# A change to a kernel

A Trainium2 kernel in raw Bass. Each change is traced through the code before it is run; then its result is given, and at the end why.

## The inputs

From the reference program:

~~~python
D_MODEL = 1024
BATCH = 1
SEQ = 256
DEPTH = 2
HEAD_DIM = 64
N_MIX_HEADS = 12
SWA_KV_HEADS = 3
SWA_WINDOW = 128
DIL_GROUPS = ((128, 1), (512, 4), (2048, 16))
DIL_HEADS = 4
MAX_DIL = 16
N_MEM = 256
MEM_HEADS = 4
BLOCK = 128
N_BUCKETS = 32
MAX_DISTANCE = 2048
D_FF = 3584
N_EXPERTS = 8
TOP_K = 2
EPS = 1e-5
NEG = -1e30
SWA_IN = N_MIX_HEADS * HEAD_DIM + 2 * SWA_KV_HEADS * HEAD_DIM + MEM_HEADS * HEAD_DIM
DIL_IN = len(DIL_GROUPS) * 3 * DIL_HEADS * HEAD_DIM + MEM_HEADS * HEAD_DIM
SWA_CAT = N_MIX_HEADS * HEAD_DIM + MEM_HEADS * HEAD_DIM
DIL_CAT = DIL_HEADS * HEAD_DIM + MEM_HEADS * HEAD_DIM
kernel_name = "hybrid_swa_sink_dilated_moe_trunk"
_drawn_inputs = setup_inputs
def setup_inputs(seed: int = 0) -> dict:
    key = jax.random.key(seed)
    ks = iter(jax.random.split(key, 32))
    f32 = jnp.float32
    n_even, n_odd = (DEPTH + 1) // 2, DEPTH // 2
    def nrm(shape, scale):
        return jax.random.normal(next(ks), shape, f32) * scale
    def gain(shape):
        return 1.0 + nrm(shape, 0.02)
    d = D_MODEL
    return {
        "x": nrm((BATCH, SEQ, d), 1.0),
        "mem": nrm((BATCH, N_MEM, d), 1.0),
        "rel_bias_table": nrm((N_BUCKETS, N_MIX_HEADS), 0.2),
        "mem_norm": gain((d,)),
        "norm_mix": gain((DEPTH, d)),
        "norm_ffn": gain((DEPTH, d)),
        "final_norm": gain((d,)),
        "swa_w_in": nrm((n_even, d, SWA_IN), d ** -0.5),
        "swa_sinks": nrm((n_even, N_MIX_HEADS), 0.5),
        "swa_w_mem_kv": nrm((n_even, d, 2 * MEM_HEADS * HEAD_DIM), d ** -0.5),
        "swa_w_out": nrm((n_even, SWA_CAT, d), SWA_CAT ** -0.5),
        "dil_w_in": nrm((n_odd, d, DIL_IN), d ** -0.5),
        "dil_w_mem_kv": nrm((n_odd, d, 2 * MEM_HEADS * HEAD_DIM), d ** -0.5),
        "dil_w_out": nrm((n_odd, DIL_CAT, d), DIL_CAT ** -0.5),
        "ffn_gate": nrm((n_even, d, D_FF), d ** -0.5),
        "ffn_up": nrm((n_even, d, D_FF), d ** -0.5),
        "ffn_down": nrm((n_even, D_FF, d), D_FF ** -0.5),
        "router": nrm((n_odd, d, N_EXPERTS), d ** -0.5),
        "moe_gate": nrm((n_odd, N_EXPERTS, d, D_FF), d ** -0.5),
        "moe_up": nrm((n_odd, N_EXPERTS, d, D_FF), d ** -0.5),
        "moe_down": nrm((n_odd, N_EXPERTS, D_FF, d), D_FF ** -0.5),
    }
def setup_inputs(seed=0):
    import zlib
    import numpy as np
    out = dict(_drawn_inputs(seed))
    spreads = {}
    factors = {'mem_norm': 6.672,
     'norm_mix': 5.164,
     'final_norm': 7.513,
     'swa_sinks': 6.37,
     'norm_ffn': 3.579}
    for name, (base, spread) in spreads.items():
        noise = np.random.default_rng([zlib.crc32(name.encode()), seed]).standard_normal(out[name].shape)
        drawn = base * np.exp(spread * noise) if base else spread * noise
        out[name] = __import__('jax').numpy.asarray(drawn.astype(out[name].dtype))
    for name, factor in factors.items():
        out[name] = (out[name] * factor).astype(out[name].dtype)
    return out
~~~

## The kernel

This version passes the check below. Parts that the changes do not touch are left out, as marked.

~~~python
from contextlib import ExitStack
import numpy as np
import concourse.bass as bass
from concourse import mybir
F32 = mybir.dt.float32
F32R = mybir.dt.float32r
I32 = mybir.dt.int32
ACT = mybir.ActivationFunctionType
ALU = mybir.AluOpType
AX = mybir.AxisListType
P = 128
D = 1024
SEQ = 256
TILES = SEQ // P
KT = D // P
DFF = 3584
FCH = 512
STEPS = DFF // FCH
FT = FCH // P
NE = 8
HD = 64
NH = 12
MH = 4
ITEMS = NH + MH
# ... lines 25 to 27 left out
RAW = 6
HIS = 4
LOS = 3
UNIT = 2048
SWA_IN = 1408
DIL_IN = 2560
HALF = P // 2
PAIRS = NE // 2
COLS = 2 * NE
RLEN = 3 * P
CHUNKS = (
    [("mk0", 512, 8, 0), ("mk1", 512, 8, 0)]
    + [("si", min(512, SWA_IN - o), 8, o) for o in range(0, SWA_IN, 512)]
    + [("so", 512, 8, o) for o in range(0, D, 512)]
    + [("di", 512, 8, o) for o in range(0, DIL_IN, 512)]
    + [("do", 512, 4, o) for o in range(0, D, 512)]
)
FFN_UNITS = STEPS * 6
PAIR_UNITS = 2 * FFN_UNITS
ROUNDS = PAIR_UNITS // RAW
def plan_units():
    first, n, ffn = [], 0, None
    for name, _, rows, _ in CHUNKS:
        if name == "di" and ffn is None:
            ffn, n = n, n + FFN_UNITS
        first.append(n)
        n += rows // 4
# ... lines 55 to 60 stand in the diff
TR0 = [sum(TR_BANKS[:i]) for i in range(len(TR_BANKS) + 1)]
T_MEM, T_MIX0, T_CAT0, T_FFN0, T_MIX1, T_CAT1, T_ROUTE = range(7)
# ... lines 63 to 89 left out
        layer, g = (0, 0) if n == 0 else (1, n - 1)
# ... lines 91 to 98 left out
    e, _, cols = w.shape
# ... lines 100 to 112 left out
def free(ap, *dims):
    return bass.AP(ap.tensor, ap.offset, [list(ap.ap[0])] + [list(d) for d in dims])
def trunk(nc, x, mem, rel_bias_table, mem_norm, norm_mix, norm_ffn, final_norm, swa_w_in, swa_sinks,
# ... lines 116 to 127 left out
    with ctx:
        def sb(name, shape, dt=F32, scope=ctx):
            return scope.enter_context(nc.sbuf_tensor(name, shape, dt))
        def sem(name):
            return ctx.enter_context(nc.semaphore(name))
        raw = sb("raw", [P, RAW, UNIT])
        whi = sb("whi", [P, HIS, UNIT], F32R)
        wlo = sb("wlo", [P, LOS, UNIT], F32R)
        h = sb("h", [P, TILES, D])
# ... lines 137 to 146 stand in the diff
        yhi_b = sb("yhi_b", [P, D], F32R)
# ... lines 148 to 150 left out
        ident, anti, before, ones, iota1 = (mats[:, i * P:(i + 1) * P] for i in range(5))
# ... lines 152 to 157 left out
        with ExitStack() as mix:
            proj = sb("proj", [P, TILES, DIL_IN], scope=mix)
            bias = sb("bias", [P, NH, SEQ], scope=mix)
            probs = sb("probs", [P, 3, 512], scope=mix)
            oraw = sb("oraw", [P, TILES, ITEMS, HD], scope=mix)
            sm = sb("sm", [P, 512], scope=mix)
        with ExitStack() as glu:
# ... lines 165 to 168 left out
            nhi = sb("nhi", [P, TILES, D], F32R, scope=glu)
            nlo = sb("nlo", [P, TILES, D], F32R, scope=glu)
# ... lines 171 to 177 stand in the diff
            low_sums = sb("low_sums", [P, FCH], F32R, scope=glu)
            rt = sb("rt", [P, 728], scope=glu)
            rw = sb("rw", [P, KT, NE], scope=glu)
            pos = sb("pos", [P, TILES, COLS], scope=glu)
# ... lines 182 to 191 left out
        ps = ctx.enter_context(nc.psum_tensor("ps", [P, 8, 512], F32))
# ... lines 193 to 199 left out
        eps_set, warm_set = sem("eps_set"), sem("warm_set")
        raw_full = [sem(f"raw_full{i}") for i in range(RAW)]
        hi_ready, lo_ready, units_done = sem("hi_ready"), sem("lo_ready"), sem("units_done")
        table_one, rows_mm, rows_sb, rows_out, bias_in = (
            sem("table_one"), sem("rows_mm"), sem("rows_sb"), sem("rows_out"), sem("bias_in"))
        sq_done, std_done, rstd_done, hn_done = sem("sq_done"), sem("std_done"), sem("rstd_done"), sem("hn_done")
        tr_done, xhi_ready, xlo_ready = sem("tr_done"), sem("xhi_ready"), sem("xlo_ready")
        chunk_done, ev_act, ev_dve, y0_done = sem("chunk_done"), sem("ev_act"), sem("ev_dve"), sem("y0_done")
        qkT_done, qk_ready, s_done, nmr_done, nm_ready = (
# ... lines 209 to 215 stand in the diff
        zero_set, ffn_added = sem("zero_set"), sem("ffn_added")
        xtf_ready, logit_done, top_in, top_exp, rank_in, rank_done, comb_ready, table_ready = (
# ... lines 218 to 225 stand in the diff
        silu_b, act_b, turned_b, thi_b, tlo_b = sem("silu_b"), sem("act_b"), sem("turned_b"), sem("thi_b"), sem("tlo_b")
        pairs_ready, y_half = sem("pairs_ready"), sem("y_half")
        yhi_ready, ylo_ready, sc_done, h_added = sem("yhi_ready"), sem("ylo_ready"), sem("sc_done"), sem("h_added")
        part_sq, part_ms = sem("part_sq"), sem("part_ms")
# ... lines 230 to 238 left out
        def kv(layer, i, t, col):
            src = proj[:, t, col:col + HD] if i < NH else memkv[:, layer, t, col:col + HD]
# ... lines 241 to 255 stand in the diff
        def token_banks(op, t):
            n = TR_BANKS[op] // TILES
            return [(t * n + i, i) for i in range(n)]
        def part(x3, half, t):
# ... lines 260 to 268 left out
        def small_t(part):
            return thi[:, :, P + HALF * part:P + HALF * (part + 1)]
        def small_turned():
# ... lines 272 to 279 stand in the diff
            col = 768 - CHUNKS[C_SI + 1][3]
# ... lines 281 to 393 left out
        def _(act):
# ... lines 395 to 402 left out
            def cut_upto(n):
                while nxt[0] < n:
                    cut(nxt[0], 0)
                    nxt[0] += 1
# ... lines 407 to 441 left out
            def chunk_out(c, dst):
                k = source_norm(c)
                cut_upto(FIRST[c] + CHUNKS[c][2] // 4 + 2)
                act.wait_ge(rstd_done, 2 * k + 1)
                act.wait_ge(chunk_done, c + 1)
                if c == C_SI + 1:
                    act.activation(*keys_twice(0), ACT.Copy, scale=rstd[:, 2 * k:2 * k + 1])
                act.activation(dst, ps[:, chunk_bank(c, 0), 0:CHUNKS[c][1]], ACT.Copy, scale=rstd[:, 2 * k:2 * k + 1])\
                    .then_inc(ev_act, 1)
            def attention(layer):
                base = ITEMS * layer
                for n in range(ITEMS + 1):
                    if n < ITEMS and n % 2 == 0:
                        pair = (base + n) // 2
# ... lines 456 to 461 stand in the diff
                        act.wait_ge(nm_ready, base + i + 1)
# ... lines 463 to 508 left out
            act.wait_ge(units_done, FIRST[C_SI])
            xT_hi(T_MIX0, 0)
            for layer in range(2):
                act.wait_ge(rows_mm, layer + 1)
                act.activation(rows[:, layer, :], ps[0:NH, 4 + layer, 0:RLEN], ACT.Copy, scale=8.0).then_inc(rows_sb, 1)
            chunk_out(1, memkv[:, 1, 0, :])
# ... lines 515 to 522 stand in the diff
                xT_hi(T_CAT0, t)
# ... lines 524 to 528 left out
            for t in range(TILES):
                act.wait_ge(ev_dve, DVE_EV[C_SO + 1] - 1 + t)
# ... lines 531 to 562 left out
            for t in range(TILES):
# ... lines 564 to 571 stand in the diff
            xT_hi(T_CAT1, 1)
            preload(ACT.Sqrt)
            def route_root(t):
                act.wait_ge(ev_dve, DVE_EV[-1] - 2 + 2 * t)
# ... lines 576 to 591 left out
            cut_upto(MOE0 + 3)
# ... lines 593 to 603 stand in the diff
                act.activation(gate[:, :], ps[:, B_GATE, 0:2], ACT.Copy).then_inc(put_now, 1)
            def y_hi(odd, b):
                dst = (yhi, yhi_b)[odd]
                act.activation(dst[:, b * 512:(b + 1) * 512], ps[:, B_Y[odd][b], :], ACT.Copy, scale=gate[:, odd:odd + 1])\
                    .then_inc(yhi_ready, 1)
            def large_silu(pair, s, unit):
                act.wait_ge(units_done, unit)
                act.activation(silu[:, 0, :], ps[:, B_GA, :], ACT.Silu).then_inc(silu_a, 1)
# ... lines 612 to 615 left out
            def low_sums_of(part, unit):
                act.wait_ge(units_done, unit)
                act.activation(low_sums[:, :], ps[:, (B_UB, B_GB)[part], :], ACT.Copy).then_inc(low_out, 1)
            def small_silu(pair, s):
                act.wait_ge(folded, STEPS * pair + s + 1)
                act.activation(silu[:, 1, :], ps[:, B_GB, :], ACT.Silu).then_inc(silu_b, 1)
# ... lines 622 to 633 stand in the diff
                    for b in range(2):
# ... lines 635 to 666 left out
                if final:
# ... lines 668 to 677 stand in the diff
            with act.Fori(0, middle) as k:
# ... lines 679 to 681 left out
            act.wait_ge(units_done, pair_unit(middle + 1, PAIR_UNITS - 3))
# ... lines 683 to 700 left out
        def _(dve):
# ... lines 702 to 713 left out
            def cut_upto(n):
                while nxt[0] < n:
                    cut(nxt[0], 0)
                    nxt[0] += 1
# ... lines 718 to 722 left out
            def gained(k, t, src, signal, value):
                dve.wait_ge(signal, value)
                wait_gain(k)
                dve.tensor_tensor(hn[:, t, :], src[:, t, :], gain[:, k % 2, :], ALU.mult).then_inc(hn_done, 1)
# ... lines 727 to 729 left out
            def norm(k, t, src):
                root(k, t)
                dve.wait_ge(rstd_done, 2 * k + t + 1)
# ... lines 733 to 740 stand in the diff
            def mem_lo(half):
                dve.wait_ge(mem_gain_ready, 1)
                for t in range(TILES):
                    b = 2 * t + half
                    dve.wait_ge(xhi_ready, TILES * half + t + 1)
                    for j in range(4):
                        kt = 4 * half + j
                        cols = slice(t * P, (t + 1) * P)
# ... lines 749 to 752 left out
            def chunk_out(c, dst):
                k = source_norm(c)
                own = rstd[:, 2 * k + 1:2 * k + 2]
                cut_upto(FIRST[c] + CHUNKS[c][2] // 4 + 2)
                dve.wait_ge(rstd_done, 2 * k + 2)
                dve.wait_ge(units_done, FIRST[c] + CHUNKS[c][2] // 4)
                if c == C_SI + 1:
                    dve.tensor_scalar(*keys_twice(1), own, None, ALU.mult)
                dve.tensor_scalar(dst, ps[:, chunk_bank(c, 1), 0:CHUNKS[c][1]], own, None, ALU.mult).then_inc(ev_dve, 1)
# ... lines 762 to 772 left out
            def attention(layer, factors, weights):
                base = ITEMS * layer
                for n in range(1, ITEMS + 3):
                    i = n - 1
                    if i < ITEMS:
# ... lines 778 to 792 left out
                            last.then_inc(nmr_done, 1)
# ... lines 794 to 799 stand in the diff
                        wait(dve, o_done, base + i - 1)
                        w = 384 if i < NH else 512
                        dve.tensor_copy(probsT[:, i % 2, 0:w], ps[:, 1 + (base + i) % 2, 0:w]).then_inc(pT_ready, 1)
                    if n in (7, 11, 15):
                        g = (n - 7) // 4
                        dve.wait_ge(o_done, 4 * (4 * layer + g + 1))
                        dve.tensor_copy(oraw[:, :, 4 * g:4 * g + 4, :].rearrange("p q i d -> p q (i d)"),
# ... lines 807 to 813 stand in the diff
                dve.tensor_tensor(dst.rearrange("p (i d) -> p i d", i=MH),
                                  ps[:, 7, t * SEQ:(t + 1) * SEQ].rearrange("p (i d) -> p i d", i=MH),
                                  free(sm[:, 108 + 16 * t:109 + 16 * t], (1, MH), (0, HD)), ALU.mult)\
                    .then_inc(cat_done, 1)
# ... lines 818 to 892 left out
            cut_upto(6)
# ... lines 894 to 908 stand in the diff
            cut_upto(FFN0 + 1)
# ... lines 910 to 955 left out
            cut_upto(FIRST[C_DI] + 2)
# ... lines 957 to 965 stand in the diff
                o = oraw[:, t, :, :].rearrange("p i d -> p (i d)")
# ... lines 967 to 1023 left out
            link(dve.tensor_tensor(one3, free(count_rank[:, 0:1], (0, NE), (1, NE)),
                                   free(job_rank[:, 0:1], (1, NE), (0, NE)), ALU.is_equal))
# ... lines 1026 to 1034 stand in the diff
                link(dve.tensor_tensor(number, one3, free(expert_no[:, 0:1], (0, NE), (1, NE)), ALU.mult))
# ... lines 1036 to 1058 left out
            def build_pick(pair):
# ... lines 1060 to 1072 stand in the diff
                    dve.wait_ge(yhi_ready, 4 * pair + 2 * odd + 1 + b)
# ... lines 1074 to 1093 left out
            def small_tlo(pair, s):
                dve.wait_ge(thi_b, STEPS * pair + s + 1)
                dve.tensor_tensor(small_t(1), small_turned(), small_t(0).bitcast(F32), ALU.subtract).then_inc(tlo_b, 1)
            def experts(pair, first=False, final=False):
# ... lines 1098 to 1129 left out
                large_tlo(pair, STEPS - 1)
# ... lines 1131 to 1146 stand in the diff
            dve.wait_ge(pairs_ready, 1)
# ... lines 1148 to 1153 left out
            def add_half(b, t):
                cols = slice(b * 512, (b + 1) * 512)
# ... lines 1156 to 1167 left out
        def _(pe):
            def three(dst, ahi, alo, bhi, blo, start, stop):
                pe.matmul(dst, ahi, bhi, start=start, stop=False)
                pe.matmul(dst, ahi, blo, start=False, stop=False)
                return pe.matmul(dst, alo, bhi, start=False, stop=stop)
            def keep_warm(bank, n):
                for _ in range(n):
                    pe.matmul(ps[:, bank, 0:SEQ], ident, mats[:, 0:SEQ], start=True, stop=True)
# ... lines 1176 to 1181 stand in the diff
                        dst, src = ps[:, b, j * P:(j + 1) * P], rows_[:, t, kt * P:(kt + 1) * P]
# ... lines 1183 to 1187 left out
            def chunk(c, op=None, between=None, by_tile=False, at=0, by_unit=False):
                _, width, rows_, _ = CHUNKS[c]
                if c >= 2:
                    pe.wait_ge(ev_act, ACT_EV[c - 2])
                    pe.wait_ge(ev_dve, DVE_EV[c - 2])
                n_units = rows_ // 4
                if by_unit or op is None and not by_tile:
# ... lines 1195 to 1200 stand in the diff
                        pe.wait_ge(lo_ready, u + 1)
                    if by_unit:
# ... lines 1203 to 1208 stand in the diff
                        cols = slice(j * width, (j + 1) * width)
                        if u == 0 and j < 3:
                            pe.wait_ge(first_lo, j + 1)
                        elif u == 0:
                            pe.wait_ge(lo_ready, 1)
                        last = three(dst, xhi[:, kt, t * P:(t + 1) * P], xlo[:, kt, t * P:(t + 1) * P],
                                     whi[:, u % HIS, cols], wlo[:, u % LOS, cols], kt == 0, kt == 4 * n_units - 1)
                    if t == TILES - 1:
                        last.then_inc(units_done, 1)
                    elif i == n_units - 1:
# ... lines 1219 to 1227 stand in the diff
                        for t in range(TILES):
                            pe.transpose(ps[:, 0, t * P:(t + 1) * P], proj[:, t, q:q + 2 * HD], anti)
                        for t in range(TILES):
                            if layer == 0 and n < NH:
                                keys = proj[:, t, K2 + n // 4 * 2 * HD:K2 + (n // 4 + 1) * 2 * HD]
                            else:
                                keys = proj[:, t, k:k + 2 * HD] if n < NH else memkv[:, layer, t, k:k + 2 * HD]
# ... lines 1235 to 1241 stand in the diff
                        pe.wait_ge(qk_ready, pair + 1)
                        if 2 <= i <= NH:
# ... lines 1244 to 1249 stand in the diff
                            for k in range(2):
                                half = slice(k * HD, (k + 1) * HD)
                                dst = ps[:, score_bank(i + k), qb * w0:qb * w0 + nk]
                                last = pe.matmul(dst, qk[half, pair % 2, qb * P:(qb + 1) * P],
                                                 qk[half, pair % 2, SEQ:SEQ + nk], start=True, stop=True)
# ... lines 1255 to 1261 stand in the diff
                        wait(pe, pT_ready, base + i - 1)
# ... lines 1263 to 1289 left out
            def unit_in(c, rounds, tiles, bank, half, first_tile_done=None):
                pe.wait_ge(lo_ready, c + RAW * rounds + 1)
                for t in range(tiles):
                    last = in_tile(c, rounds, t, bank, half)
                    if first_tile_done is not None and t == 0:
                        last.then_inc(first_tile_done, 1)
                last.then_inc(units_done, 1)
# ... lines 1297 to 1344 left out
            pe.wait_ge(ev_act, ACT_EV[0])
            pe.wait_ge(ev_dve, DVE_EV[0])
# ... lines 1347 to 1350 left out
            chunk(C_SI, T_MIX0)
# ... lines 1352 to 1365 stand in the diff
            for t in range(TILES):
                for i in range(2):
                    pe.wait_ge(lo_ready, FFN0 + i + 1)
                    pe.wait_ge(xlo_ready, TR0[T_FFN0] + 2 * t + i + 1)
                    last = in_tile(FFN0 + i, 0, t, B_U, i)
                    if t == 1:
                        last.then_inc(units_done, 1)
# ... lines 1373 to 1389 left out
            for t in range(TILES):
                pe.wait_ge(tlo_ready, EV_MOE - 1 + t)
                for i in range(2):
                    u = FFN0 + FFN_UNITS - 2 + i
                    pe.wait_ge(lo_ready, u + 1)
                    last = out_tile(u, t, i, True, turned_last(t))
                    if t == 1:
                        last.then_inc(units_done, 1)
# ... lines 1398 to 1400 left out
                        norm_transposed(3, T_MIX1, 0)
# ... lines 1402 to 1410 stand in the diff
            keep_warm(2, 3)
            pe.wait_ge(ev_act, ACT_EV[C_DO - 1])
            pe.wait_ge(ev_dve, DVE_EV[C_DO - 1])
            for t in range(TILES):
                for c in (C_DO, C_DO + 1):
                    u = FIRST[c]
                    pe.wait_ge(lo_ready, u + 1)
                    pe.wait_ge(xlo_ready, TR0[T_CAT1] + t + 1)
                    for kt in range(4):
                        cols = slice(kt * 512, (kt + 1) * 512)
# ... lines 1421 to 1442 left out
            pe.matmul(ps[:, B_RANK, NE:2 * NE], ones, sel[0], start=True, stop=False)
# ... lines 1444 to 1468 stand in the diff
                src = ((yhi, ylo), (yhi_b, ylo_b))[odd][lo]
# ... lines 1470 to 1483 left out
            def scatter_last(pair):
# ... lines 1485 to 1490 left out
                for b in range(2):
                    pe.wait_ge(yhi_ready, 4 * pair + 3 + b)
# ... lines 1493 to 1504 stand in the diff
                        last = pe.matmul(ps[0:HALF, bank, :], own, lo, start=False, stop=False)
# ... lines 1506 to 1508 left out
                last.then_inc(units_done, 1)
            def small_products(c, half, j, b, stop, begin=False):
                ft = 2 * half + j
                cols = slice(j * D + b * 512, j * D + b * 512 + 512)
# ... lines 1513 to 1540 left out
            def small_turn(pair, s):
                pe.wait_ge(act_b, STEPS * pair + s + 1)
                for j in range(FT):
                    last = pe.transpose(ps[:, B_GB, j * P:(j + 1) * P], act_h[:, 1, j * P:(j + 1) * P], ident)
                last.then_inc(turned_b, 1)
# ... lines 1546 to 1550 left out
            def large_out(c, rounds, half, final=False, begin=False):
                unit_out(c, rounds, [(thi[:, :, 0:P], tlo[:, :, 0:P])], half, final, begin)
# ... lines 1553 to 1562 stand in the diff
                    small_in(MOE0 + 4 + i, r, B_UB, i)
# ... lines 1564 to 1570 left out
                fold(pair, 0, 1)
# ... lines 1572 to 1584 stand in the diff
                        small_in(c + 6 + i, rs, B_GB, i)
                    if begin:
                        pe.wait_ge(put_now, 2 * pair + 2)
# ... lines 1588 to 1591 left out
                    for i in range(2):
                        small_out(c + 10 + i, rs, i, begin=begin)
# ... lines 1594 to 1618 stand in the diff
            middle = pe.value_load(jobs_i[0:1, 0:1], min_val=PAIRS - 2, max_val=2 * PAIRS - 2)
            with pe.Fori(0, middle) as k:
# ... lines 1621 to 1644 left out
~~~

## The check

Each version is built for the chip and then run in the instruction-level simulator with its race detector on. The run must end, and the outputs must be finite and agree with the reference within bounds. A version can fail by a data race, a semaphore race, a deadlock, NaN or inf, wrong values, a read of memory that it has not written, or a refusal by the build. The simulator fills memory that was never written with NaN and refuses most reads of bytes that still belong to an earlier tile.

## Change 1, to the kernel above

~~~diff
--- before.py
+++ after.py
@@ -55,6 +55,7 @@
     return first, ffn, n
 FIRST, FFN0, MOE0 = plan_units()
 C_SI, C_SO, C_DI, C_DO = 2, 5, 7, 12
+LAST_IN = (C_SO - 1, C_DO - 1)
 ACT_EV = [sum(CHUNKS[i][0] not in ("so", "do") for i in range(c + 1)) for c in range(len(CHUNKS))]
 DVE_EV = [sum(2 if CHUNKS[i][0] in ("so", "do") else 1 for i in range(c + 1)) for c in range(len(CHUNKS))]
 TR_BANKS = [4, 4, 4, 4, 4, 2, 4]
@@ -137,10 +138,11 @@
         hn = sb("hn", [P, TILES, D])
         with ExitStack() as attending:
             qk = sb("qk", [P, 2, 512], scope=attending)
-        xhi = sb("xhi", [P, KT, SEQ], F32R)
         with ExitStack() as attending:
+            sb("under_xhi", [P, KT, SEQ], scope=attending)
             probsT = sb("probsT", [P, 2, 512], scope=attending)
-        xlo = sb("xlo", [P, KT, SEQ], F32R)
+        xx = sb("xx", [P, 2, KT, SEQ], F32R)
+        xhi, xlo = xx[:, 0, :, :], xx[:, 1, :, :]
         gain = sb("gain", [P, 2, D])
         with ExitStack() as until_routing:
             memkv = sb("memkv", [P, 2, TILES, 512], scope=until_routing)
@@ -171,7 +173,6 @@
             yhi = sb("yhi", [P, D], F32R, scope=glu)
             ylo = sb("ylo", [P, D], F32R, scope=glu)
             zero = sb("zero", [P, 512], F32R, scope=glu)
-            pick = sb("pick", [P, TILES, 2, P], F32R, scope=glu)
             put = sb("put", [P, 2, SEQ], F32R, scope=glu)
             gate = sb("gate", [P, 2], scope=glu)
             lower = sb("lower", [P, HALF], F32R, scope=glu)
@@ -209,7 +210,8 @@
             sem("qkT_done"), sem("qk_ready"), sem("s_done"), sem("nmr_done"), sem("nm_ready"))
         p_ready, pT_done, pT_ready, o_done, o_out = (
             sem("p_ready"), sem("pT_done"), sem("pT_ready"), sem("o_done"), sem("o_out"))
-        fexp_in, fexp_out, cat_done = sem("fexp_in"), sem("fexp_out"), sem("cat_done")
+        fexp_in, fexp_out, cat_done, heads_mixed = (
+            sem("fexp_in"), sem("fexp_out"), sem("cat_done"), sem("heads_mixed"))
         dve_chain = sem("dve_chain")
         g_done, silu_ready, act_ready, t_done, thi_ready, tlo_ready = (
             sem("g_done"), sem("silu_ready"), sem("act_ready"), sem("t_done"), sem("thi_ready"), sem("tlo_ready"))
@@ -218,8 +220,8 @@
             sem("xtf_ready"), sem("logit_done"), sem("top_in"), sem("top_exp"), sem("rank_in"), sem("rank_done"),
             sem("comb_ready"), sem("table_ready"))
         nhi_ready, nlo_ready = sem("nhi_ready"), sem("nlo_ready")
-        pick_ready, gx_done, put_done, gxhi, gxlo, put_now = (
-            sem("pick_ready"), sem("gx_done"), sem("put_done"), sem("gxhi"), sem("gxlo"), sem("put_now"))
+        pick_ready, gx_done, put_done, gx_out, put_now = (
+            sem("pick_ready"), sem("gx_done"), sem("put_done"), sem("gx_out"), sem("put_now"))
         silu_a, act_a, turned_a, thi_a, tlo_a = (
             sem("silu_a"), sem("act_a"), sem("turned_a"), sem("thi_a"), sem("tlo_a"))
         lower_set, low_out, folded = sem("lower_set"), sem("low_out"), sem("folded")
@@ -241,15 +243,18 @@
             return src
         B_U, B_G, B_Y = (0, 1), (2, 3), ((4, 5), (6, 7))
         B_UA, B_GA, B_UB, B_GB = 0, 2, 1, 3
-        B_X, B_PUT, B_GATE, B_SC, B_SC_LAST = (0, 1, 2, 3), 4, 5, (4, 5, 6, 7), (0, 1, 2, 3)
+        B_X, B_X_FIRST = (0, 1, 2, 3, 0, 1, 2, 3), (0, 1, 2, 3, 4, 5, 6, 7)
+        B_PUT, B_GATE, B_SC, B_SC_LAST = 4, 5, (4, 5, 6, 7), (0, 1, 2, 3)
         B_LG, B_RANK = (4, 6), 5
         def score_bank(i):
-            return 3 + i % 3
+            return (3, 5, 4)[i % 3]
         def normed(k, t):
             return 2 * (k - 1) + t + 1
         def source_norm(c):
             return 0 if c < C_SI else 1 if c < C_SO else 3
         def chunk_bank(c, t):
+            if c in LAST_IN and t == 1:
+                return 7
             return 4 + 2 * t + (c - C_DI) % 2 if C_DI <= c < C_DO else 4 + 2 * (c % 2) + t
         def uses(c, rounds):
             return c // RAW + 1 + rounds
@@ -272,8 +277,13 @@
             return ps[:, B_GB, :].rearrange("p (k t) -> p k t", k=FT)[:, :, 0:HALF]
         def pair_unit(pair, i):
             return MOE0 + PAIR_UNITS * pair + i + 1
-        def two(bank):
-            return ps[:, bank, :].rearrange("p (k t) -> p k t", k=2)
+        GX = 2 * P + 2 * HALF
+        gathered = free(xx[:, 0, 0, 0:1], (GX, KT), (1, GX))
+        LARGE_HI, LARGE_LO = slice(0, P), slice(P + 2 * HALF, GX)
+        SMALL_HI, SMALL_BOTH = slice(P, P + HALF), slice(P, P + 2 * HALF)
+        pick = free(xx[:, 1, KT // 2, 0:1], (P + 3 * HALF, TILES), (1, P + 3 * HALF))
+        def picks_of(t, odd):
+            return pick[:, t, HALF:HALF + P] if odd == 0 else pick[:, t, HALF + P:3 * HALF + P]
         K2 = SWA_IN
         def keys_twice(t):
             dst = free(proj[:, t, K2:K2 + 1], (2 * HD, 3), (HD, 2), (1, HD))
@@ -456,6 +466,9 @@
                         act.wait_ge(qkT_done, pair + 1)
                         wait(act, s_done, base + n - 2)
                         act.activation(qk[:, pair % 2, :], ps[:, 0, :], ACT.Copy).then_inc(qk_ready, 1)
+                    if n == 0:
+                        c = LAST_IN[layer]
+                        chunk_out(c, proj[:, 0, CHUNKS[c][3]:CHUNKS[c][3] + CHUNKS[c][1]])
                     if n >= 1:
                         i = n - 1
                         bank = score_bank(i)
@@ -515,8 +528,9 @@
             xT_hi(T_MIX0, 1)
             chunk_out(C_SI, proj[:, 0, 0:CHUNKS[C_SI][1]])
             preload(ACT.Exp)
-            for c in range(C_SI + 1, C_SO):
+            for c in range(C_SI + 1, LAST_IN[0]):
                 chunk_out(c, proj[:, 0, CHUNKS[c][3]:CHUNKS[c][3] + CHUNKS[c][1]])
+            cut_upto(FIRST[LAST_IN[0]] + 4)
             act.wait_ge(rows_out, 32)
             attention(0)
             for t in range(TILES):
@@ -564,8 +578,9 @@
                 act.wait_ge(ffn_added, 2 * t + 2)
                 norm_root(3, t, h)
             preload(ACT.Exp)
-            for c in range(C_DI, C_DO):
+            for c in range(C_DI, LAST_IN[1]):
                 chunk_out(c, proj[:, 0, CHUNKS[c][3]:CHUNKS[c][3] + CHUNKS[c][1]])
+            cut_upto(FIRST[LAST_IN[1]] + 4)
             attention(1)
             xT_hi(T_CAT1, 0)
             cut_upto(MOE0 + 1)
@@ -593,11 +608,10 @@
             act.wait_ge(top_in, 1)
             act.activation(rt[:, 160:176], rt[:, 160:176], ACT.Exp).then_inc(top_exp, 1)
             preload(ACT.Silu)
-            def gather_hi(pair):
-                for b in range(4):
-                    act.wait_ge(gx_done, 4 * pair + b + 1)
-                    act.activation(xhi[:, 2 * b:2 * b + 2, 0:P + HALF], two(B_X[b])[:, :, 0:P + HALF], ACT.Copy)\
-                        .then_inc(gxhi, 1)
+            def gather_out(pair, n, banks=B_X):
+                act.wait_ge(gx_done, 4 * pair + n + 1)
+                b = banks[2 * n]
+                act.activation(gathered[:, 2 * n:2 * n + 2, :], ps[:, b:b + 2, 0:GX], ACT.Copy).then_inc(gx_out, 1)
             def put_out(pair):
                 act.wait_ge(put_done, pair + 1)
                 act.activation(put[:, :, :].rearrange("p o t -> p (o t)"), ps[:, B_PUT, :], ACT.Copy).then_inc(put_now, 1)
@@ -622,12 +636,16 @@
             def small_thi(pair, s):
                 act.wait_ge(turned_b, STEPS * pair + s + 1)
                 act.activation(small_t(0), small_turned(), ACT.Copy).then_inc(thi_b, 1)
+            def next_rows(pair):
+                for n in range(1, 3):
+                    gather_out(pair + 1, n)
+                act.wait_ge(units_done, pair_unit(pair, PAIR_UNITS - 3))
+                for b in range(2):
+                    y_hi(0, b)
+                gather_out(pair + 1, 3)
             def experts(pair, first=False, final=False):
                 r = ROUNDS * pair
                 if not first:
-                    act.wait_ge(units_done, pair_unit(pair - 1, PAIR_UNITS - 3))
-                    for b in range(2):
-                        y_hi(0, b)
                     cut(MOE0 + 1, r)
                     cut(MOE0 + 2, r)
                     act.wait_ge(units_done, pair_unit(pair - 1, PAIR_UNITS - 1))
@@ -668,10 +686,12 @@
                     small_thi(pair, STEPS - 1)
                 cut(MOE0 + PAIR_UNITS - 1, r)
                 if not final:
+                    small_thi(pair, STEPS - 1)
+                    gather_out(pair + 1, 0)
                     cut(MOE0 + PAIR_UNITS, r)
-                    small_thi(pair, STEPS - 1)
-                    gather_hi(pair + 1)
-            gather_hi(0)
+                    next_rows(pair)
+            for n in range(4):
+                gather_out(0, n, B_X_FIRST)
             experts(0, first=True)
             act.wait_ge(pairs_ready, 1)
             middle = act.value_load(jobs_i[0:1, 0:1], min_val=PAIRS - 2, max_val=2 * PAIRS - 2)
@@ -733,8 +753,10 @@
                 wait_gain(k)
                 dve.scalar_tensor_tensor(hn[:, t, :], src[:, t, :], rstd[:, 2 * k + t:2 * k + t + 1],
                                          gain[:, k % 2, :], ALU.mult, ALU.mult).then_inc(hn_done, 1)
-            def xT_lo(op, t):
+            def xT_lo(op, t, halves=(0, 1)):
                 for b, half in token_banks(op, t):
+                    if half not in halves:
+                        continue
                     dve.wait_ge(xhi_ready, TR0[op] + b + 1)
                     dve.tensor_tensor(part(xlo, half, t), four(b), part(xhi, half, t).bitcast(F32), ALU.subtract)\
                         .then_inc(xlo_ready, 1)
@@ -794,6 +816,9 @@
                         dve.wait_ge(nmr_done, 2 * (base + i + 1))
                         dve.tensor_scalar(free(sm[:, 32 + i:33 + i], (16, 2)), free(sm[:, i:i + 1], (16, 2)), -0.125,
                                           None, ALU.mult).then_inc(nm_ready, 1)
+                    if n == 2:
+                        c = LAST_IN[layer]
+                        chunk_out(c, proj[:, 1, CHUNKS[c][3]:CHUNKS[c][3] + CHUNKS[c][1]])
                     i = n - 3
                     if 0 <= i < ITEMS:
                         dve.wait_ge(pT_done, base + i + 1)
@@ -807,7 +832,9 @@
                                         ps[:, 6 + g % 2, :].rearrange("p (q c) -> p q c", q=2)).then_inc(o_out, 1)
                     if n == NH + 1:
                         factors()
-                weights()
+                    if n == ITEMS + 1:
+                        weights()
+            def memory_weights():
                 link(dve.reciprocal(wts[:, :, NH:], den[:, :, NH:]))
             def memory_out(layer, t, dst):
                 dve.wait_ge(o_done, 4 * (4 * layer + 4))
@@ -894,15 +921,23 @@
             xT_lo(T_MIX0, 0)
             chunk_out(1, memkv[:, 1, 1, :])
             xT_lo(T_MIX0, 1)
-            for c in range(C_SI, C_SO):
+            for c in range(C_SI, LAST_IN[0]):
                 chunk_out(c, proj[:, 1, CHUNKS[c][3]:CHUNKS[c][3] + CHUNKS[c][1]])
+            cut_upto(FIRST[LAST_IN[0]] + 4)
             attention(0, factors0, weights0)
-            for t in range(TILES):
-                dve.tensor_tensor(hn[:, t, 0:NH * HD].rearrange("p (i d) -> p i d", i=NH), oraw[:, t, 0:NH, :],
-                                  free(sm[:, 96 + 16 * t:97 + 16 * t], (1, NH), (0, HD)), ALU.mult)
-                memory_out(0, t, hn[:, t, NH * HD:])
-            for t in range(TILES):
-                xT_lo(T_CAT0, t)
+            def heads_out(t, a, b):
+                return dve.tensor_tensor(hn[:, t, a * HD:b * HD].rearrange("p (i d) -> p i d", i=b - a), oraw[:, t, a:b, :],
+                                         free(sm[:, 96 + 16 * t + a:97 + 16 * t + a], (1, b - a), (0, HD)), ALU.mult)
+            heads_out(0, 0, 8).then_inc(heads_mixed, 1)
+            heads_out(0, 8, NH)
+            memory_weights()
+            memory_out(0, 0, hn[:, 0, NH * HD:])
+            heads_out(1, 0, 8).then_inc(heads_mixed, 1)
+            xT_lo(T_CAT0, 0, (0,))
+            heads_out(1, 8, NH)
+            memory_out(0, 1, hn[:, 1, NH * HD:])
+            xT_lo(T_CAT0, 0, (1,))
+            xT_lo(T_CAT0, 1)
             cut_upto(FIRST[C_SO + 1] + 2)
             for t in range(TILES):
                 chunk_add(C_SO, t)
@@ -957,9 +992,11 @@
             xT_lo(T_MIX1, 1)
             for t in range(TILES):
                 root(3, t)
-            for c in range(C_DI, C_DO):
+            for c in range(C_DI, LAST_IN[1]):
                 chunk_out(c, proj[:, 1, CHUNKS[c][3]:CHUNKS[c][3] + CHUNKS[c][1]])
+            cut_upto(FIRST[LAST_IN[1]] + 4)
             attention(1, factors1, weights1)
+            memory_weights()
             for t in range(TILES):
                 link(dve.tensor_tensor(oraw[:, t, 0:NH, :], oraw[:, t, 0:NH, :],
                                        free(sm[:, 96 + 16 * t:97 + 16 * t], (1, NH), (0, HD)), ALU.mult))
@@ -1026,9 +1063,10 @@
             link(dve.tensor_tensor(place, twice, free(rt[:, 368:369], (NE, 2), (0, NE), (1, NE)), ALU.mult))
             link(dve.tensor_reduce(pos[:, :, 0:NE], place, AX.X, ALU.add))
             def make_pick(t, col):
-                dve.tensor_scalar(pick[:, t, 0, :], iota1, pos[:, t, col(0)], None, ALU.is_equal).then_inc(pick_ready, 1)
-                dve.tensor_scalar(pick[:, t, 1, :].rearrange("p (r s) -> p r s", r=2), free(iota1[:, 0:1], (0, 2), (1, HALF)),
+                dve.tensor_scalar(pick[:, t, 0:HALF], iota1[:, 0:HALF], pos[:, t, col(1)], None, ALU.is_equal)
+                dve.tensor_scalar(picks_of(t, 1).rearrange("p (r s) -> p r s", r=2), free(iota1[:, 0:1], (0, 2), (1, HALF)),
                                   pos[:, t, col(1)], None, ALU.is_equal).then_inc(pick_ready, 1)
+                dve.tensor_scalar(picks_of(t, 0), iota1, pos[:, t, col(0)], None, ALU.is_equal).then_inc(pick_ready, 1)
             for t in range(TILES):
                 make_pick(t, lambda odd: slice(odd, odd + 1))
             def expert_numbers():
@@ -1060,13 +1098,6 @@
                 dve.wait_ge(put_done, pair)
                 for t in range(TILES):
                     make_pick(t, lambda odd: bass.ds(2 * pair + odd, 1))
-            def gather_lo(pair):
-                for b in range(4):
-                    dve.wait_ge(gxhi, 4 * pair + b + 1)
-                    k = slice(2 * b, 2 * b + 2)
-                    dve.tensor_tensor(xlo[:, k, 0:P], two(B_X[b])[:, :, 0:P], xhi[:, k, 0:P].bitcast(F32), ALU.subtract)
-                    dve.tensor_tensor(xhi[:, k, P + HALF:2 * P], two(B_X[b])[:, :, P + HALF:2 * P],
-                                      xhi[:, k, P:P + HALF].bitcast(F32), ALU.subtract).then_inc(gxlo, 1)
             def y_lo(pair, odd):
                 hi, lo = ((yhi, ylo), (yhi_b, ylo_b))[odd]
                 for b in range(2):
@@ -1131,16 +1162,11 @@
                 cut(MOE0 + PAIR_UNITS - 3, r)
                 small_mul(pair, STEPS - 1)
                 cut(MOE0 + PAIR_UNITS - 2, r)
-                if final:
-                    small_tlo(pair, STEPS - 1)
+                small_tlo(pair, STEPS - 1)
                 cut(MOE0 + PAIR_UNITS - 1, r)
                 if not final:
                     cut(MOE0 + PAIR_UNITS, r)
-                    small_tlo(pair, STEPS - 1)
-                    gather_lo(pair + 1)
             expert_numbers()
-            cut_upto(MOE0 + 2)
-            gather_lo(0)
             cut_upto(MOE0 + 3)
             combine_gates()
             experts(0, first=True)
@@ -1176,6 +1202,12 @@
             def transpose_x(op, t):
                 turned = op in (T_CAT0, T_CAT1)
                 for b, half in token_banks(op, t):
+                    if op == T_CAT0 and half == 0:
+                        pe.wait_ge(heads_mixed, t + 1)
+                    elif op == T_CAT0:
+                        if t == 0:
+                            keep_warm(4, 2)
+                        pe.wait_ge(cat_done, t + 1)
                     for j in range(4):
                         kt = 4 * half + j
                         rows_ = memx if op == T_MEM else hn
@@ -1195,6 +1227,8 @@
                     order = [(i, t) for i in range(n_units) for t in range(TILES)]
                 else:
                     order = [(i, t) for t in range(TILES) for i in range(n_units)]
+                if c in LAST_IN:
+                    order = order[:-1]
                 for step, (i, t) in enumerate(order):
                     u = FIRST[c] + i
                     if u > 0:
@@ -1203,6 +1237,8 @@
                         pe.wait_ge(xlo_ready, TR0[op] + step + 1)
                     elif op is not None:
                         pe.wait_ge(xlo_ready, TR0[op] + t * n_units + i + 1)
+                    if c in LAST_IN and (i, t) == (0, 1):
+                        pe.wait_ge(ev_dve, DVE_EV[c - 1])
                     dst = ps[:, chunk_bank(c, t), 0:width]
                     for j in range(4):
                         kt = 4 * i + j
@@ -1219,9 +1255,20 @@
                         last.then_inc(chunk_done, 1)
                     if step == at and between is not None:
                         between()
+            def rest_of_chunk(c, first, end):
+                width, u = CHUNKS[c][1], FIRST[c] + 1
+                for j in range(first, end):
+                    cols = slice(j * width, (j + 1) * width)
+                    last = three(ps[:, chunk_bank(c, 1), 0:width], xhi[:, 4 + j, P:2 * P], xlo[:, 4 + j, P:2 * P],
+                                 whi[:, u % HIS, cols], wlo[:, u % LOS, cols], False, j == 3)
+                if end == 4:
+                    last.then_inc(units_done, 1)
             def attention(layer):
                 base = ITEMS * layer
                 for n in range(ITEMS + 4):
+                    if n == 8:
+                        pe.wait_ge(ev_act, ACT_EV[LAST_IN[layer]])
+                        pe.wait_ge(ev_dve, DVE_EV[LAST_IN[layer]])
                     if n < ITEMS and n % 2 == 0:
                         q, k, _ = items[layer][n]
                         wait(pe, qk_ready, (base + n) // 2)
@@ -1235,7 +1282,7 @@
                             last = pe.transpose(ps[:, 0, SEQ + t * P:SEQ + (t + 1) * P], keys, ident)
                         last.then_inc(qkT_done, 1)
                     if n == 0:
-                        keep_warm(1, 2)
+                        rest_of_chunk(LAST_IN[layer], 0, 2)
                     i = n - 1
                     if 0 <= i < ITEMS and i % 2 == 0:
                         pair = (base + i) // 2
@@ -1244,6 +1291,8 @@
                             pe.wait_ge(nm_ready, base + i - 1)
                         elif i > NH:
                             pe.wait_ge(p_ready, 2 * (base + i - 1))
+                        if i == 2:
+                            pe.wait_ge(ev_act, ACT_EV[LAST_IN[layer]])
                         w0 = P if i < NH else SEQ
                         for qb in range(TILES):
                             nk = w0 if qb == 0 else SEQ
@@ -1255,7 +1304,7 @@
                                 if qb == TILES - 1:
                                     last.then_inc(s_done, 1)
                         if i == 0:
-                            keep_warm(1, 3)
+                            rest_of_chunk(LAST_IN[layer], 2, 4)
                     i = n - 3
                     if 0 <= i < ITEMS:
                         pe.wait_ge(p_ready, 2 * (base + i + 1))
@@ -1352,14 +1401,13 @@
             for c in range(C_SI + 1, C_SO):
                 chunk(c)
             pe.wait_ge(const_in, 16)
-            keep_warm(1, 2)
-            pe.wait_ge(ev_act, ACT_EV[C_SO - 1])
-            pe.wait_ge(ev_dve, DVE_EV[C_SO - 1])
+            pe.wait_ge(ev_act, ACT_EV[C_SO - 2])
+            pe.wait_ge(ev_dve, DVE_EV[C_SO - 2])
             attention(0)
             def mixed_transposed(layer, op, t):
-                pe.wait_ge(cat_done, 2 * layer + t + 1)
+                if layer == 1:
+                    pe.wait_ge(cat_done, 2 + t + 1)
                 transpose_x(op, t)
-            keep_warm(4, 3)
             mixed_transposed(0, T_CAT0, 0)
             chunk(C_SO, T_CAT0, lambda: mixed_transposed(0, T_CAT0, 1))
             chunk(C_SO + 1, None, lambda: norm_transposed(2, T_FFN0, 0), True, 2)
@@ -1402,9 +1450,8 @@
             chunk(C_DI, T_MIX1, lambda: norm_transposed(3, T_MIX1, 1))
             for c in range(C_DI + 1, C_DO):
                 chunk(c)
-            keep_warm(1, 2)
-            pe.wait_ge(ev_act, ACT_EV[C_DO - 1])
-            pe.wait_ge(ev_dve, DVE_EV[C_DO - 1])
+            pe.wait_ge(ev_act, ACT_EV[C_DO - 2])
+            pe.wait_ge(ev_dve, DVE_EV[C_DO - 2])
             attention(1)
             keep_warm(2, 2)
             mixed_transposed(1, T_CAT1, 0)
@@ -1444,25 +1491,25 @@
             pe.matmul(ps[:, B_RANK, NE:2 * NE], before, sel[1], start=False, stop=True).then_inc(rank_done, 1)
             pe.matmul(ps[:, B_RANK + 2, 0:NE], ones, sel[0], start=True, stop=False)
             pe.matmul(ps[:, B_RANK + 2, 0:NE], ones, sel[1], start=False, stop=True).then_inc(rank_done, 1)
-            def gather(pair, first=False):
+            def gather(pair, kts, banks=B_X):
                 pe.wait_ge(pick_ready, 4 * pair + 4)
-                for kt in range(KT):
-                    dst = ps[:, B_X[kt // 2], kt % 2 * SEQ:(kt % 2 + 1) * SEQ]
-                    for n, (t, part) in enumerate([(t, part) for t in range(TILES) for part in (nhi, nlo)]):
-                        last = pe.matmul(dst, part[:, t, kt * P:(kt + 1) * P], pick[:, t, :, :], start=n == 0, stop=n == 3)
+                for kt in kts:
+                    for part, picks, dst in ((nhi, slice(HALF, 2 * P), slice(0, GX // 2)),
+                                             (nlo, slice(0, GX // 2), slice(GX // 2, GX))):
+                        for t in range(TILES):
+                            last = pe.matmul(ps[:, banks[kt], dst], part[:, t, kt * P:(kt + 1) * P], pick[:, t, picks],
+                                             start=t == 0, stop=t == 1)
                     if kt % 2 == 1:
                         last.then_inc(gx_done, 1)
-                    if kt == KT - 3 and not first:
-                        pe.wait_ge(tlo_b, STEPS * pair)
             def put_turned(pair):
                 for odd in range(2):
                     for t in range(TILES):
                         pe.transpose(ps[:, B_PUT, odd * SEQ + t * P:odd * SEQ + (t + 1) * P],
-                                     pick[:, t, odd, :].bitcast(F32), ident)
+                                     picks_of(t, odd).bitcast(F32), ident)
                 pe.wait_ge(comb_ready, 1)
                 for odd in range(2):
                     for t in range(TILES):
-                        last = pe.matmul(ps[:, B_GATE, odd:odd + 1], pick[:, t, odd, :].bitcast(F32),
+                        last = pe.matmul(ps[:, B_GATE, odd:odd + 1], picks_of(t, odd).bitcast(F32),
                                          comb[:, t, bass.ds(2 * pair + odd, 1)], start=t == 0, stop=t == 1)
                 last.then_inc(put_done, 1)
             def place(odd, lo, b, bank, start, stop):
@@ -1493,12 +1540,20 @@
                     place(1, 0, b, B_SC_LAST, False, False)
                     pe.wait_ge(ylo_ready, 4 * pair + 3 + b)
                     place(1, 1, b, B_SC_LAST, False, True)
+            def large_in(c, rounds, bank, half):
+                pe.wait_ge(lo_ready, c + RAW * rounds + 1)
+                for j in range(4):
+                    kt = 4 * half + j
+                    cols = slice(j * FCH, (j + 1) * FCH)
+                    last = three(ps[:, bank, :], gathered[:, kt, LARGE_HI], gathered[:, kt, LARGE_LO], whi[:, c % HIS, cols],
+                                 wlo[:, c % LOS, cols], kt == 0, kt == KT - 1)
+                last.then_inc(units_done, 1)
             def small_in(c, rounds, bank, half):
                 pe.wait_ge(lo_ready, c + RAW * rounds + 1)
                 for j in range(4):
                     kt = 4 * half + j
                     cols = slice(j * FCH, (j + 1) * FCH)
-                    both, own = xhi[:, kt, P:2 * P], xhi[:, kt, P:P + HALF]
+                    both, own = gathered[:, kt, SMALL_BOTH], gathered[:, kt, SMALL_HI]
                     hi, lo = whi[:, c % HIS, cols], wlo[:, c % LOS, cols]
                     if kt < KT - 1:
                         pe.matmul(ps[:, bank, :], both, hi, start=kt == 0, stop=False)
@@ -1553,10 +1608,10 @@
             def experts(pair, first=False, final=False):
                 r = ROUNDS * pair
                 for i in range(2):
-                    pe.wait_ge(gxlo, 4 * pair + 2 * i + 2)
-                    unit_in(MOE0 + i, r, 1, (B_UA,), i)
+                    pe.wait_ge(gx_out, 4 * pair + (3 + i if not first else 2 + 2 * i))
+                    large_in(MOE0 + i, r, B_UA, i)
                 for i in range(2):
-                    unit_in(MOE0 + 2 + i, r, 1, (B_GA,), i)
+                    large_in(MOE0 + 2 + i, r, B_GA, i)
                 if not first:
                     scatter(pair - 1)
                 for i in range(2):
@@ -1572,13 +1627,13 @@
                 def step(s, begin=False):
                     c, rs = MOE0 - 4, r + 2 * s
                     for i in range(2):
-                        unit_in(c + i, rs, 1, (B_UA,), i)
+                        large_in(c + i, rs, B_UA, i)
                     small_turn(pair, s - 1)
                     for i in range(2):
                         small_in(c + 2 + i, rs, B_UB, i)
                     pe.wait_ge(tlo_a, STEPS * pair + s)
                     for i in range(2):
-                        unit_in(c + 4 + i, rs, 1, (B_GA,), i)
+                        large_in(c + 4 + i, rs, B_GA, i)
                     fold(pair, s, 0)
                     pe.wait_ge(tlo_b, STEPS * pair + s)
                     for i in range(2):
@@ -1594,25 +1649,28 @@
                 step(1, True)
                 with pe.Fori(2, STEPS) as s:
                     step(s)
+                if not final:
+                    gather(pair + 1, (0,))
                 pe.wait_ge(tlo_a, STEPS * pair + STEPS)
                 large_out(MOE0 + PAIR_UNITS - 4, r, 0, True)
-                if final:
-                    small_turn(pair, STEPS - 1)
+                small_turn(pair, STEPS - 1)
+                if not final:
+                    gather(pair + 1, (1, 2))
                 large_out(MOE0 + PAIR_UNITS - 3, r, 1, True)
-                if not final:
-                    small_turn(pair, STEPS - 1)
-                    gather(pair + 1)
                 pe.wait_ge(tlo_b, STEPS * pair + STEPS)
                 if final:
                     small_out_by_halves(MOE0 + PAIR_UNITS - 2, r)
                 else:
+                    gather(pair + 1, (3,))
                     for i in range(2):
+                        pe.wait_ge(gx_out, 4 * pair + 4 + i + 1)
+                        gather(pair + 1, (4 + 2 * i, 5 + 2 * i))
                         small_out(MOE0 + PAIR_UNITS - 2 + i, r, i, True)
             pe.wait_ge(nlo_ready, 2)
             pe.wait_ge(zero_set, 2)
             pe.wait_ge(lower_set, 1)
             keep_warm(6, 2)
-            gather(0, first=True)
+            gather(0, range(KT), B_X_FIRST)
             keep_warm(6, 1)
             experts(0, first=True)
             pe.wait_ge(pairs_ready, 1)
~~~

### Trace

1. The hunks in diff order.
   - `LAST_IN = (4, 11)`.
   - `xhi`/`xlo` become halves of `xx`; `under_xhi` is added as a spacer, and `pick` leaves the glu scope.
   - New semaphores are `heads_mixed` and `gx_out`; `gxhi` and `gxlo` go.
   - `B_X` and `B_X_FIRST` replace the four gather banks. `score_bank` becomes (3,5,4), and `chunk_bank` puts tile 1 of a last input chunk in bank 7.
   - New views are `gathered`, `pick` and `picks_of`.
   - ACT: the last chunk's output moves into attention; `gather_out` and `next_rows` appear.
   - DVE: `xT_lo` by halves, the chunk output at n==2, `weights` moved, `heads_out`, a new `make_pick`, no `gather_lo`.
   - PE: split waits in `transpose_x`, `rest_of_chunk`, `gather` per kt, `large_in`, and a new tail of `experts`.

2. Layout of `xx`: 2·8·256 = 4096 elements. `GX` = 384, so `gathered` covers 0..3072. `pick` starts at 2048+1024 = 3072 and takes 2·320 = 640, ending at 3712. They are disjoint and inside the tensor. `qk` (1024 elements) lies under xhi kt 0..3, and `under_xhi` puts `probsT` under xlo kt 0..3. `rest_of_chunk` reads kt 4..7 only, so neither overwrites its operands.

3. Does `rest_of_chunk` find its weights? Chunk 4 holds units 8 and 9. The shortened order is (0,0),(0,1),(1,0), and the left-over work is (1,1). Unit 9 sits in `whi` slot 1 and `wlo` slot 0. `cut_upto(12)` fills units 10 and 11, in lo slots 1 and 2, so unit 9 survives. `units_done` for unit 9 now comes at `end == 4`. Chunk 11 has units 64 and 65, and cutting to 67 takes lo slots 0 and 1, while 65 is in slot 2. Counts agree.

4. Banks in attention. Tile 1 of chunk 4 or 11 goes to bank 7, last used by tile 1 of chunk 3 or 10; `pe.wait_ge(ev_dve, DVE_EV[c - 1])` precedes (0,1). Tile 0 is in bank 4. Items 0 and 1 use banks 3 and 5; item 2 uses bank 4, after `if i == 2: pe.wait_ge(ev_act, ...)`. Bank 7 is next written by head group 1, whose first product falls at n = 8 by the offsets, and both evacuations are waited for there. DVE at n==2 needs `rest_of_chunk(…, 2, 4)`, issued at PE n = 1 behind no DVE wait of that trip. No cycle.

5. Do the split heads feed the right columns? `heads_out(t,0,8)` writes columns 0..511, which are kt 0..3, guarded by `heads_mixed` t+1. The rest is guarded by `cat_done`. `xT_lo` orders its increments as bank 0, bank 1, then tile 1, matching `xlo_ready`. `keep_warm(4, 2)` overwrites the scores of item 14, already consumed through `p_ready`. The bodies of `weights0` and `weights1` are left out.

6. The new pick. Columns 0..63 are small, 64..191 large, 192..319 the small pattern twice. `nhi` with 64..255 gives large hi and small hi in 0..191; `nlo` with 0..191 gives small lo and large lo in 192..383. `SMALL_BOTH` = 128..255 and `LARGE_LO` = 256..383 match. Two groups share a bank, but the first is complete before the second starts. The Trainium skill's PSUM page states that `first_mm` clears bits and not data, so the first result stands. `pick_ready` gets two increments per tile, four per pair.

7. The tail for a non-final pair. kt 0 goes to bank 0 after the steps. kt 1 follows `small_turn`, which waits for `act_b`, and kt 2 follows `tlo_a`. kt 3 follows `tlo_b`. kt 4 and 5 reuse banks 0 and 1 after `gx_out` 4p+5, the copy with n = 0; kt 6 and 7 reuse banks 2 and 3 after 4p+6. The next pair's first `large_in` writes bank 0 after `gx_out` 4(p+1)+3, so the n = 2 copy has read it. What the large turn and its waits do is left out, though `tlo_a` before `B_GA` agrees with bank 2.

8. Does `next_rows` lock against PE? ACT's copy 0 waits for kt 1, copy 1 for kt 3, copy 2 for kt 5; PE waits for copy 0 before kt 4 and copy 1 before kt 6. `y_hi(0, b)` needs unit 81, issued before kt 3. DVE's `small_tlo` is now before cuts 83 and 84, and ACT's `small_thi` precedes its cut 84. Every wait points backwards. `yhi_ready` still gains two per pair there.

9. The first gather uses other banks: `gather(0, range(KT), B_X_FIRST)` with `(0, 1, 2, 3, 4, 5, 6, 7)`. kt 6 lands in bank 6, columns 0..383, and kt 7 in bank 7. The fourth `gx_done` increment rides on the last matmul of kt 7. ACT then runs `gather_out(0, 3, B_X_FIRST)`: after `gx_done` ≥ 4 it reads `ps[:, 6:8, 0:384]`.

10. What does PE do next? The unchanged line `keep_warm(6, 1)` follows the gather directly. It issues `pe.matmul(ps[:, bank, 0:SEQ], ident, mats[:, 0:SEQ], start=True, stop=True)` with bank 6, so it overwrites columns 0..255 of the bank that holds kt 6. Is there a wait between? None: `keep_warm` contains none, and the first `pe.wait_ge(gx_out, ...)` stands inside `experts(0, first=True)`, after it. In the old code the gather used banks 0..3, so bank 6 was idle.

11. Could ACT always be done first? Its read is released by the last gather matmul, which immediately precedes the warm matmul on PE, and ACT has copies 0 to 2 before it. Nothing makes PE wait for copy 3, nor ACT for the warm matmul. The PSUM page also names a TensorE write against a ScalarE read of one bank and quadrant as a collision. If PE lands first, kt 6 of both first experts holds matrix constants, giving wrong values as well. The `keep_warm(6, 2)` before the gather is harmless, being earlier on the same queue.

12. Weighing. The attention rework and the steady-state gather close on their counts. The missing order on bank 6 exists on every schedule and is met at the first pair, before any value is compared. The forecast is a data race on PSUM bank 6 between `keep_warm(6, 1)` and the fourth `gather_out` of pair 0.

Verdict before the run: it fails with a data race (chance of passing: 4 in 100).

### Result

The version failed with a data race.

~~~text
PsumBankConflict: PSUM bank conflict (core 0): Activation READ(ps) and the earlier PE WRITE(ps) both use PSUM bank 6, partitions 0-31, and nothing orders them: the earlier instruction is PE instruction #2220 and engine Activation is only synchronized with PE instructions through #2219.
Prior Instruction I-5512 :  PE Matmult out=[dt.float32@ps_set+3072:[[4096, 128], [1, 256]]] in=[dt.float32@mats_set:[[752, 128], [1, 256]], dt.float32@mats_set:[[752, 128], [1, 128]]] start_tensor_calc=True stop_tensor_calc=True tile_size=(128, 128) tile_position=(0, 0) 
Current Instruction I-1270 : ACT Activation wait:S[gx_done]>=4 out=[dt.float32r@xx_set+2304:[[4096, 128], [1, 768]]] in=[dt.float32@ps_set+3072:[[4096, 128], [512, 2], [1, 384]], 0, 1, 0] func=ActivationFunctionType.Copy  update:S[gx_out]++1
~~~

## Trying a fix

Steps 9 to 11 found it: the PE write in bank 6 is `keep_warm(6, 1)`, and the Activation read waiting on `gx_done` ≥ 4 is `gather_out(0, 3, B_X_FIRST)`. The warm matmul needs a bank already copied: bank 1, after `gx_out` reaches 1.

~~~diff
--- before.py
+++ after.py
@@ -1672,5 +1672,6 @@
             keep_warm(6, 2)
             gather(0, range(KT), B_X_FIRST)
-            keep_warm(6, 1)
+            pe.wait_ge(gx_out, 1)
+            keep_warm(1, 1)
             experts(0, first=True)
             pe.wait_ge(pairs_ready, 1)
~~~

The first copy reads banks 0 and 1 and alone brings `gx_out` to 1, so the warm matmul follows the only pending read of bank 1. That copy waits only for `gx_done` ≥ 1, issued earlier, so no cycle forms. Later products in bank 1 start afresh on the same queue. No count or space changes. The remaining risk is the steady-state tail; the large turn and its waits are left out. Chance of passing: 83 in 100.

The patched version passed the check.

The pass confirms that bank 6 was the fault and that no second one shows in the simulator, the steady-state tail included; the patched version was not run on a chip. The patch cures the fault. The warm matmul can no longer overlap the first copy. Bank 6 after the fourth copy, or no warm matmul, would close the race too.

## Why change 1 failed

The rule is that a PE write and an ACT read of one bank and quadrant must be ordered; it comes from the Trainium skill's PSUM page. Before the change the first gather filled only banks 0 to 3, so the warm matmul met no pending read. A chip would be harmed too if the accesses overlapped: the page says colliding reads mostly return wrong data.

The trace in hindsight. The forecast was right. Steps 9 to 11 decided it, and they hold.

Step 5 left the bodies of `weights0` and `weights1` unseen, and step 7 the large turn and its waits. Step 4 took the time of head group 1's first product from offsets, since those lines are left out. The patched version keeps all of these, so its pass settles those doubts as far as the simulator goes.

To carry over. When a change moves results into PSUM banks that used to be idle, check every other write left on those banks, warm-up matmuls included: each must be ordered before the new results or wait until the other engine has read them.
